# A change to a kernel

A Trainium2 kernel in raw Bass. Each change is traced through the code before it is run; then its result is given, and at the end why.

## The inputs

From the reference program:

~~~python
D_MODEL = 1024
BATCH = 1
SEQ = 256
DEPTH = 2
N_META = 16
CHUNK = 128
PAD = CHUNK - N_META
EPS = 1e-6
NEG_INF = -1e30
D_FF = 2816
FOX_HEADS = 8
FOX_DIM = 64
FOX_W = FOX_HEADS * FOX_DIM
GDN_HEADS = 4
GDN_DK = 128
GDN_DV = 128
GDN_CONV = 4
GDN_QKW = GDN_HEADS * GDN_DK
GDN_VW = GDN_HEADS * GDN_DV
GDN_QKV = 2 * GDN_QKW + GDN_VW
HYB_SIZES = (FOX_W, FOX_W, FOX_W, FOX_HEADS, GDN_QKV, GDN_HEADS, GDN_HEADS, GDN_VW)
HYB_IN = 3 * FOX_W + FOX_HEADS + GDN_QKV + 2 * GDN_HEADS + GDN_VW
MIX_W = FOX_W + GDN_VW
RWKV_HEAD = 64
RWKV_HEADS = D_MODEL // RWKV_HEAD
RWKV_DECAY_LORA = 64
RWKV_A_LORA = 64
RWKV_GATE_LORA = 160
RWKV_GN_EPS = 64e-5
_first_inputs = first_inputs
_narrow_inputs = first_inputs
ATTN_HEADS = 8
HEAD_DIM = 64
ATTN_W = ATTN_HEADS * 2 * HEAD_DIM
Q_BLOCK = 128
LRU_W = D_MODEL
LRU_BLOCKS = 8
LRU_BW = LRU_W // LRU_BLOCKS
LRU_C = 8.0
CONV_W = 4
N_BRANCH = 2
IN_COLS = 3 * ATTN_W + 2 * LRU_W + N_BRANCH * D_MODEL
PEER_HEADS = 8
N_KEYS = 128
def setup_inputs(seed=0):
    out = dict(first_inputs(seed))
    for name, value in second_inputs(seed + 1).items():
        if name != "x":
            out[name + "_2"] = value
    return out
def setup_inputs(seed=0):
    import zlib
    import numpy as np
    out = dict(_drawn_inputs(seed))
    spreads = {}
    factors = {'lambda_qk_2': 3.553,
     'subln_g_2': 29.877,
     'conv_b_2': 6.587,
     'gate_a_b_2': 23.674,
     'gate_x_b_2': 22.879}
    for name, (base, spread) in spreads.items():
        noise = np.random.default_rng([zlib.crc32(name.encode()), seed]).standard_normal(out[name].shape)
        drawn = base * np.exp(spread * noise) if base else spread * noise
        out[name] = __import__('jax').numpy.asarray(drawn.astype(out[name].dtype))
    for name, factor in factors.items():
        out[name] = (out[name] * factor).astype(out[name].dtype)
    return out
~~~

## The kernel

This version passes the check below. Parts that the changes do not touch are left out, as marked.

~~~python
import itertools
import math
from collections import namedtuple
from contextlib import ExitStack, contextmanager
import numpy as np
import concourse.bass as bass
from concourse import mybir
F32 = mybir.dt.float32
U32 = mybir.dt.uint32
ALU = mybir.AluOpType
ACT = mybir.ActivationFunctionType
AX = mybir.AxisListType.X
P = 128
D = 1024
KD = D // P
SEQ = 256
META = 16
T = SEQ + META
FF = 2816
KF = FF // P
EPS = 1e-6
# ... lines 22 to 24 left out
RWKV_H, RWKV_N = 16, 64
RWKV_PAIRS = RWKV_H // 2
GN_EPS = 64e-5
C = 64
NC = -(-T // C)
TP = NC * C
LEVELS = 6
TOK_TILES = [(0, P), (P, P), (2 * P, T - 2 * P)]
NEG = -1e30
REGION = 5632
SLOT = REGION // 2
def named(**items):
    return namedtuple("Named", items)(**items)
# ... lines 38 to 43 left out
VEC, NV = columns([
# ... lines 45 to 55 left out
NKEPT = CONST["ones64"][0]
def constant(cst, name, rows=slice(None), first=0, n=None):
    kept, early = cst
# ... lines 59 to 86 left out
    for name, first, heads, wide, value in (("sel", ROW_F, FOX_H, P, -8.0), ("sel_g64", ROW_A, GDN_H, C, 1.0),
                                            ("sel", ROW_A, GDN_H, P, 1.0), ("sel", ROW_B, GDN_H, P, 1.0),
                                            ("spread_one", 0, KD, P, 1.0), ("spread_two", 0, 2 * KD, P // 2, 1.0)):
# ... lines 90 to 112 left out
        sems = {n: ctx.enter_context(nc.semaphore(n)) for n in ("act_step", "dve_step", "pool_step") + names}
# ... lines 114 to 121 left out
class Weights:
    def __init__(self, nc, ctx):
        self.ring = ctx.enter_context(nc.sbuf_tensor("weight_ring", [P, 2 * REGION], F32))
        self.landed = [[ctx.enter_context(nc.semaphore(f"weights_landed_{r}{s}")) for s in range(2)] for r in range(2)]
    def slot(self, region, s, wide):
        at = region * REGION + s * SLOT
        return self.ring[:, at:at + wide]
    def first(self, eng, region, tile, wide):
# ... lines 130 to 136 left out
def vec(ctx_vec, name, first=0, n=None):
    at, wide = VEC[name]
    return ctx_vec[:, at + first:at + first + (wide if n is None else n)]
def square_tile(act, S, x, norm, m, done, cols):
    if m >= 2:
        act.wait_ge(S.summed, m - 1)
    to = norm.sums if m == 0 else norm.squares[:, m % 2, :]
# ... lines 144 to 152 left out
def norm_act(act, S, rs, bank):
    act.wait_ge(S.square_sum, 1)
    act.activation(rs, bank, ACT.Sqrt, bias=EPS, scale=1.0 / D).then_inc(S.root, 1)
# ... lines 156 to 158 left out
def head_sums(pe, cst, src, tiles, heads_per_tile, out, done):
    rows = KD * heads_per_tile
    for m in range(tiles):
        pick = constant(cst, ("pick_one", "pick_two")[heads_per_tile - 1], first=rows - heads_per_tile * (m + 1), n=rows)
        mm = pe.matmul(out[0:rows, :], pick, src[:, m, :], start=(m == 0), stop=(m == tiles - 1))
    mm.then_inc(done, 1)
def spread_head(pe, cst, rows, m, heads_per_tile, out):
    n = KD * heads_per_tile
    spread = constant(cst, ("spread_one", "spread_two")[heads_per_tile - 1], slice(0, n), m * P, P)
    return pe.matmul(out, spread, rows[0:n, :], start=True, stop=True)
NORM = ("square_sum", "root")
NEXT_NORM = ("squares", "summed", "scaled")
def gemm_pe(pe, w, region, count, halves, rhs, banks, ready, free, ktiles=KD, hidden=None):
    with pe.Fori(0, count // 2) as i:
        for s in range(2):
            pe.wait_ge(w.landed[region][s], 16 * (i + 1))
            wt = w.slot(region, s, halves * ktiles * P).rearrange("p (h k m) -> p h k m", h=halves, k=ktiles)
            for h in range(halves):
                pe.wait_ge(free, (2 * i + s) * halves + h + 1)
                for k in range(ktiles):
                    if hidden is not None and s == h == 0:
                        pe.wait_ge(hidden, k + 3)
                    mm = pe.matmul(banks[s * halves + h], wt[:, h, k, :], rhs[:, k, :],
                                   start=(k == 0), stop=(k == ktiles - 1))
                mm.then_inc(ready, 1)
def first_block(nc, a, w, x, xn, norm, late_const, cst, vcs, psum, psum_all):
    def const(name, rows=slice(None), first=0, n=None):
        return constant(cst, name, rows, first, n)
    ones, ident, ones64 = const("ones"), const("ident"), const("ones64")
    def pair_tiles(name, *lead):
        return lambda i: a[name][(*lead, i)]
    W2 = 2 * KD * P
    plan = [
        (pair_tiles("ffn_in", 0), W2), (pair_tiles("ffn_out", 0), FF),
# ... lines 193 to 199 stand in the diff
        w.rest(sp, g % 2, *plan[g], count, tile_ready, per)
        if cleared is not None:
            for sem in w.landed[cleared]:
                sp.sem_clear(sem)
# ... lines 204 to 210 stand in the diff
            rs = norm.rs[:, cols]
            with phase(nc, *NORM, *NEXT_NORM, "tile_ready", "bank_free", "gate_ready", "hidden_ready", "out_ready", "out_free", "consts",
                       shared=w.landed[(g + 1) % 2]) as (block, S):
                @block.sync
                def _(sp):
                    load_rest(sp, g, KF, S.tile_ready, 2, cleared=None)
                    load_rest(sp, g + 1, KD, S.out_ready, 1, cleared=g % 2)
                    if g == 0:
                        sp.wait_ge(late_const, 16 * 2)
                @block.tensor
                def _(pe):
                    norm_pe(pe, S, ones, norm, banks[7], cols)
                    gemm_pe(pe, w, g % 2, KF, 2, xn[:, :, cols], banks[0:4], S.tile_ready, S.bank_free)
# ... lines 224 to 229 stand in the diff
                            act.wait_ge(S.bank_free, 4 + 4 * i + 2 * s + 1)
                            act.activation(gate[:, s, :], gate[:, s, :], ACT.Silu).then_inc(S.gate_ready, 1)
                    squares_act(act, S, S.out_free, 2, cols)
                @block.vector
                def _(dve):
                    step = Steps(dve, S.dve_step)
                    dve.sem_inc(S.bank_free, 4)
                    dve.sem_inc(S.out_free, 2)
                    dve.sem_inc(S.hidden_ready, 2)
                    norm_dve(dve, S, step, rs)
                    with dve.Fori(0, KF // 2) as i:
                        for s in range(2):
                            up = hid[:, 2 * i + s, :]
                            dve.wait_ge(S.tile_ready, 4 * i + 2 * s + 1)
                            dve.wait_ge(S.hidden_ready, 2 * i + s + 1)
                            dve.tensor_tensor(gate[:, s, :], banks[2 * s], rs, ALU.mult).then_inc(S.bank_free, 1)
                            dve.wait_ge(S.tile_ready, 4 * i + 2 * s + 2)
                            dve.tensor_tensor(up, banks[2 * s + 1], rs, ALU.mult).then_inc(S.bank_free, 1)
                            dve.wait_ge(S.bank_free, 4 + 4 * i + 2 * s + 2)
                            dve.wait_ge(S.gate_ready, 2 * i + s + 1)
                            dve.tensor_tensor(up, up, gate[:, s, :], ALU.mult).then_inc(S.hidden_ready, 1)
                    add_back(dve, S, 0.5, banks[4:6], S.out_ready, S.out_free, cols, gain)
    def add_back(dve, S, scale, banks, ready, free, cols, gain):
        n = len(banks)
        for m in range(KD):
            dve.wait_ge(ready, m + 1)
            dve.scalar_tensor_tensor(out=x[:, m, cols], in0=banks[m % n], scalar=scale, in1=x[:, m, cols],
                                     op0=ALU.mult, op1=ALU.add).then_inc(free, 1)
            if gain is not None:
                dve.wait_ge(free, n + m + 1)
                dve.tensor_scalar(xn[:, m, cols], x[:, m, cols], gain[:, m:m + 1], None, ALU.mult).then_inc(S.scaled, 1)
# ... lines 261 to 276 left out
    def solve_pe(pe, S, c, groups, b, banks_of):
        def products(s, out, left, right, done):
            first = stream_columns(groups, s).start
# ... lines 280 to 302 left out
    def solve_dve(dve, S, step, c, groups, b, banks_of, beside=None):
# ... lines 304 to 335 left out
        sb = lambda k, shape: cx.enter_context(nc.sbuf_tensor(f"{name}_{k}", shape, F32))
        return named(NT=sb("NT", [P, n])[:, :], NL=sb("NL", [P, LEVELS, n]) if NL is None else NL[:, 0:LEVELS * n].rearrange("p (l n) -> p l n", l=LEVELS), X=sb("X", [P, n]), XT=sb("XT", [P, n]), Y=Y[:, 0:n])
    def hybrid(g):
        banks = [b[:, 0:T] for b in psum]
        NZ = 24
        PADC = CONV - 1
        with ExitStack() as cx:
# ... lines 343 to 345 left out
            rows = sb("rows", [P, TP])
            mixed = sb("mixed", [P, KD, T])
            cum = sb("cum", [64, TP])
# ... lines 349 to 353 left out
            with ExitStack() as c1:
                conv = c1.enter_context(nc.sbuf_tensor("conv_out", [P, 12, T], F32))
                wv = c1.enter_context(nc.sbuf_tensor("wv", [P, KD, 512], F32))
# ... lines 357 to 360 left out
                with phase(nc, *NORM, "tile_ready", "bank_free", "side_weights", "v_ready", "v_read", "rows_ready", "conv_ready", "silu_ready", "held",
                           "token_sums", "token_root", shared=w.landed[g % 2]) as (block, S):
                    @block.sync
                    def _(sp):
                        load_rest(sp, g, NZ // 2, S.tile_ready, 2)
# ... lines 366 to 705 left out
            with ExitStack() as c6:
# ... lines 707 to 713 left out
                with phase(nc, "forgets", "forgets_in", "biased", "fox_scores", "added", "shifted", "exps", "probs", "turned", "turned_in", "fox_out", "fox_read") as (block, S):
# ... lines 715 to 756 left out
                    def _(dve):
# ... lines 758 to 763 left out
                        def bias(n):
# ... lines 765 to 794 left out
                    def _(act):
                        def exps(u):
# ... lines 797 to 801 left out
                            last.then_inc(S.exps, 1)
                        for h in range(FOX_H):
                            act.wait_ge(S.forgets, h + 1)
                            act.activation(plain[:, h, :], psum[4 + h % 4][:, 0:T], ACT.Copy).then_inc(S.forgets_in, 1)
# ... lines 806 to 818 left out
            with phase(nc, *NEXT_NORM, "tile_ready", "bank_free", shared=w.landed[(g + 1) % 2]) as (block, S):
                @block.sync
                def _(sp):
                    load_rest(sp, g + 1, KD // 2, S.tile_ready, 2)
                @block.tensor
                def _(pe):
                    gemm_pe(pe, w, (g + 1) % 2, KD // 2, 2, mixed, banks[0:4], S.tile_ready, S.bank_free)
                @block.scalar
                def _(act):
                    squares_act(act, S, S.bank_free, 4, whole)
                @block.vector
# ... lines 830 to 1029 stand in the diff
                    G = RWKV_PAIRS
                    arc = sb("arc", [P, G, 2 * C], c4)
                    dup = {n: sb(f"{n}_dup", [P, G, 2, C], c4) for n in "bkv"}
                    tok = {n: sb(f"{n}_tok", [P, G, C], c4) for n in "bkv"}
                    rb, ak, rk = (sb(n, [P, G * C], c4) for n in ("arb_t", "aak_t", "ark_t"))
                    rhs, U, state, scaled = (sb(n, [P, G, C], c4) for n in ("rw_rhs", "rw_u", "rw_state", "rw_scaled"))
                    fac = sb("rw_fac", [P, 2, KD], c4)
# ... lines 1037 to 1041 left out
                    with phase(nc, *SOLVE, "dve_held", "chunk_in", "scores", "scores_read", "turned", "turned_in", "rhs_product", "rhs_ready", "u_product",
# ... lines 1043 to 1090 left out
                        def _(act):
                            with act.Fori(0, NC) as c:
                                for n, name in enumerate("bkv"):
                                    act.wait_ge(S.turned, 3 * c + n + 1)
                                    src = two(4 + 2 * (n % 2))
# ... lines 1096 to 1143 left out
                with phase(nc, "sums", "centred", "y_squares", "variances", "y_root", "y_inverse", "y_spread") as (block, S):
# ... lines 1145 to 1154 left out
                    def _(act):
                        act.wait_ge(S.centred, 1)
                        act.activation(sq[:, :, :], yt[:, :, tail], ACT.Square).then_inc(S.y_squares, 1)
                        act.wait_ge(S.variances, 1)
                        act.activation(inverse, tail_banks[7][0:RWKV_H, :], ACT.Sqrt, bias=GN_EPS, scale=1.0 / RWKV_N).then_inc(S.y_root, 1)
                    @block.vector
                    def _(dve):
                        step = Steps(dve, S.dve_step)
                        dve.wait_ge(S.sums, KD)
# ... lines 1164 to 1167 left out
                        dve.reciprocal(inverse, inverse).then_inc(S.y_inverse, 1)
# ... lines 1169 to 1178 left out
                with phase(nc, *NEXT_NORM, "tile_ready", "bank_free", shared=w.landed[(g + 3) % 2]) as (block, S):
                    @block.sync
                    def _(sp):
                        load_rest(sp, g + 3, KD // 2, S.tile_ready, 2)
                    @block.tensor
                    def _(pe):
                        gemm_pe(pe, w, (g + 3) % 2, KD // 2, 2, yt[:, :, tail], tail_banks[0:4], S.tile_ready, S.bank_free)
                    @block.scalar
                    def _(act):
                        squares_act(act, S, S.bank_free, 4, tail)
                    @block.vector
                    def _(dve):
                        dve.sem_inc(S.bank_free, 4)
                        add_back(dve, S, 1.0, tail_banks[0:4], S.tile_ready, S.bank_free, tail, vec(vcs, "ffn_norm", 3 * KD, KD))
# ... lines 1193 to 1200 stand in the diff
        @block.scalar
        def _(act):
            norm_act(act, S, rs, psum[7][:, 0:T - META])
        @block.tensor
        def _(pe):
            norm_pe(pe, S, ones, norm, psum[7][:, 0:T - META], tail)
        @block.vector
        def _(dve):
            step = Steps(dve, S.dve_step)
            gain = vec(vcs, "final_norm")
# ... lines 1211 to 1222 left out
PH, NKEYS, TOPK = 8, 128, 16
# ... lines 1224 to 1231 left out
def constants2():
# ... lines 1233 to 1236 left out
    bias = np.where(rel[:, None, :] >= 0, -8.0 * slopes[None, :, None] * rel[:, None, :], 8 * NEG)
# ... lines 1238 to 1243 left out
def second_block(nc, a, w, h, spare, cst, psum, psum_all):
    with ExitStack() as ctx:
        vcs = ctx.enter_context(nc.sbuf_tensor("vec2_sb", [P, NV2], F32))
# ... lines 1247 to 1251 left out
        banks = [b[:, 0:T2] for b in psum]
        W2 = 2 * KD * P
        def const(name):
            return constant(cst, name)
        def vec2(name, first=0, n=None):
# ... lines 1257 to 1294 left out
        with nc.Fori(0, DEPTH) as l:
            tile = {n: (lambda i, n=n: a[n][l, i]) for n in ("w_in2", "br_attn", "br_lru", "w_out2", "peer_q")}
            with ExitStack() as mixer:
# ... lines 1298 to 1306 left out
                with nc.sbuf_tensor("wv2", [P, KD, D], F32) as wv:
                    with phase(nc, "tile_ready", "bank_free", "vectors", "v_weights", "v_ready", "soft_exp", "soft_log", "lam_sums", "lam_exp",
                               "constants", shared=w.landed[0]) as (block, S):
                        @block.sync
                        def _(sp):
                            sp.dma_start(vcs[:, :], a["vec2"][l]).then_inc(S.vectors, 16)
                            w.first(sp, 0, tile["w_in2"], W2)
                            w.rest(sp, 0, tile["w_in2"], W2, NQK // 2, S.tile_ready, 2)
                            w.first(sp, 1, late_tile, W2)
# ... lines 1316 to 1387 left out
                        def _(sp):
                            w.rest(sp, 1, late_tile, W2, (NZ - NQK) // 2, S.late_ready, 1)
                            w.first(sp, 0, tile["br_attn"], W2)
# ... lines 1391 to 1508 left out
                        def _(sp):
                            sp.dma_start(wg[:, :, :, :], a["lru_w"][l]).then_inc(S.gate_weights, 16)
                            w.rest(sp, 0, tile["br_attn"], W2, KD // 2, S.branch_ready, 2)
                            w.first(sp, 1, tile["br_lru"], W2)
# ... lines 1513 to 1585 left out
                    with phase(nc, "tile_ready", "bank_free", shared=w.landed[region]) as (block, S):
                        @block.sync
                        def _(sp):
                            w.rest(sp, region, tile[name], W2, KD // 2, S.tile_ready, 2)
                            w.first(sp, 1 - region, tile[nxt], W2)
                        @block.tensor
                        def _(pe):
                            gemm_pe(pe, w, region, KD // 2, 2, src, banks[0:4], S.tile_ready, S.bank_free)
# ... lines 1594 to 1642 left out
                    def _(sp):
                        sp.dma_start(keys[:, :, :], a["sub_keys"][l]).then_inc(S.keys_in, 16)
                        w.rest(sp, 1, tile["peer_q"], W2, PH, S.query_ready, 1)
                        sp.wait_ge(S.keys_in, 16)
# ... lines 1647 to 1873 left out
def tiles_of(wt, halves=1):
# ... lines 1875 to 1885 left out
    rows = np.zeros((D, 96), hyb.dtype)
    rows[:, ROW_F:ROW_F + 8], rows[:, ROW_A:ROW_A + 4], rows[:, ROW_B:ROW_B + 4] = ff, ga, gb
    bias, alog = np.zeros((P, 1), hyb.dtype), np.zeros((P, 1), hyb.dtype)
# ... lines 1889 to 1909 left out
        "rwkv_r": tiles_of(f("rwkv_w_r")[0], 2), "rwkv_k": tiles_of(f("rwkv_w_k")[0], 2),
        "rwkv_v": tiles_of(f("rwkv_w_v")[0], 2), "rwkv_o": tiles_of(f("rwkv_w_o")[0], 2),
# ... lines 1912 to 1946 left out
        xn = ctx.enter_context(nc.sbuf_tensor("xn", [P, KD, T], F32))
        kept = ctx.enter_context(nc.sbuf_tensor("cst", [P, NKEPT], F32))
# ... lines 1949 to 1954 left out
            vcs = sb("vcs", [P, NV])[:, :]
# ... lines 1956 to 1970 left out
                def _(act):
                    act.dma_start(vcs, a["vec"]).then_inc(S.vec_in, 16)
                    act.wait_ge(S.x_in, 16 * 2)
                    for m in range(KD):
                        square_tile(act, S, x, norm, m, S.squares, whole)
                    act.wait_ge(S.vec_in, 16)
# ... lines 1977 to 1991 left out
            def _(sp):
                sp.dma_start(out, h).then_inc(S.stored, 16)
                sp.wait_ge(S.stored, 16)
# ... lines 1995 to 2009 left out
~~~

## The check

Each version is built for the chip and then run in the instruction-level simulator with its race detector on. The run must end, and the outputs must be finite and agree with the reference within bounds. A version can fail by a data race, a semaphore race, a deadlock, NaN or inf, wrong values, a read of memory that it has not written, or a refusal by the build. The simulator fills memory that was never written with NaN and refuses most reads of bytes that still belong to an earlier tile.

## Change 1, to the kernel above

~~~diff
--- before.py
+++ after.py
@@ -193,7 +193,7 @@
         (pair_tiles("hyb_in"), W2), (pair_tiles("hyb_out"), W2),
         (pair_tiles("ffn_in", 1), W2), (pair_tiles("ffn_out", 1), FF),
         (pair_tiles("ffn_in", 2), W2), (pair_tiles("ffn_out", 2), FF),
-        (pair_tiles("rwkv_r"), W2), (pair_tiles("rwkv_k"), W2), (pair_tiles("rwkv_v"), W2), (pair_tiles("rwkv_o"), W2),
+        (pair_tiles("rwkv_k"), W2), (pair_tiles("rwkv_v"), W2), (pair_tiles("rwkv_r"), W2), (pair_tiles("rwkv_o"), W2),
         (pair_tiles("ffn_in", 3), W2), (pair_tiles("ffn_out", 3), FF),
     ]
     def load_rest(sp, g, count, tile_ready, per, cleared=None):
@@ -204,7 +204,7 @@
         if g + 1 < len(plan):
             w.first(sp, (g + 1) % 2, *plan[g + 1])
     whole, tail = slice(0, T), slice(META, T)
-    def ffn(g, n, cols, gain):
+    def ffn(g, n, cols, gain, side_loads=()):
         wide = cols.stop - cols.start
         with nc.sbuf_tensor(f"hidden_{n}", [P, KF, wide], F32) as hid, nc.sbuf_tensor(f"gate_{n}", [P, 2, wide], F32) as gate:
             banks = [b[:, 0:wide] for b in psum]
@@ -224,6 +224,8 @@
                     gemm_pe(pe, w, (g + 1) % 2, KD, 1, hid, banks[4:6], S.out_ready, S.out_free, KF, hidden=S.hidden_ready)
                 @block.scalar
                 def _(act):
+                    for to, name in side_loads:
+                        act.dma_start(to, a[name]).then_inc(lora_in, 16)
                     norm_act(act, S, rs, banks[7])
                     with act.Fori(0, KF // 2) as i:
                         for s in range(2):
@@ -830,200 +832,234 @@
                 def _(dve):
                     dve.sem_inc(S.bank_free, 4)
                     add_back(dve, S, 1.0, banks[0:4], S.tile_ready, S.bank_free, whole, vec(vcs, "ffn_norm", KD, KD))
-    def rwkv(g):
+    rwkv_keep = named(**{n: [P, KD, T] for n in ("gate", "bonus")}, **{n: [P, KD, TP] for n in ("r", "k", "v", "a", "kk")},
+                      decay_end=[P, KD, NC], decay_mid=[P, KD, NC])
+    def lora_weights(kept):
+        flat = lambda t: t[:, :, :].rearrange("p m t -> p (m t)")
+        k, v, gate = flat(kept.k), flat(kept.v), flat(kept.gate)
+        rows = lambda t, n: t.rearrange("p (k m) -> p k m", m=n)
+        return named(w1=rows(v[:, 0:512], 64), g2=v[:, 512:1536], g2b=v[0:32, 1536:2560], a1=rows(k[:, 0:512], 64),
+                     w2a2=rows(k[0:64, 512:2560], D), g1=rows(gate[:, 0:KD * 160], 160))
+    def rwkv(g, kept, lora):
         banks = [b[:, 0:T] for b in psum]
         MU_R, MU_W, MU_K, MU_V, MU_A, MU_G = range(6)
+        FALL = math.exp(-0.5)
         with ExitStack() as cx:
             sb = lambda n, shape, where=cx: where.enter_context(nc.sbuf_tensor(n, shape, F32))
-            gate = sb("rw_gate", [P, KD, T])
-            bonus = sb("bonus", [P, KD, T])
-            r, k, v, a_, kk = (sb(n, [P, KD, TP]) for n in ("rw_r", "rw_k", "rw_v", "rw_a", "rw_kk"))
-            decay_end = sb("decay_end", [P, KD, NC])
-            decay_mid = sb("decay_mid", [P, KD, NC])
+            gate, bonus, r, k, v, a_, kk, decay_end, decay_mid = kept
             with ExitStack() as c0:
                 cum = sb("rw_cum", [P, KD, TP], c0)
                 xx = sb("xx", [P, KD, T], c0)
-                mix = [sb("mix_a", [P, KD, T], c0), sb("mix_b", [P, KD, T], c0)]
-                def mix_dve(dve, which, dst):
-                    mu = vec(vcs, "mu", which * KD, KD)
-                    for m in range(KD):
-                        last = dve.scalar_tensor_tensor(out=dst[:, m, :], in0=xx[:, m, :], scalar=mu[:, m:m + 1], in1=xn[:, m, :],
-                                                        op0=ALU.mult, op1=ALU.add)
-                    return last
-                with phase(nc, *NORM) as (block, S):
-                    @block.scalar
-                    def _(act):
-                        norm_act(act, S, norm.rs[:, :], banks[7])
+                mix_a, mix_b = sb("mix_a", [P, KD, T], c0), sb("mix_b", [P, KD, T], c0)
+                hw = bonus[0:64, 0:2, :]
+                temp = norm.squares
+                hg = temp[:, 0, :], temp[0:32, 1, :]
+                ring = norm.sums[:, :], norm.rs[:, :]
+                DECAY_OUT, RATE_OUT, GATE_IN, GATE_OUT, KK_SUM, RK_SUM, SIDE = 2, 10, 18, 20, 28, 36, 36
+                side_bank = lambda n: banks[4 + n % 4]
+                with phase(nc, *NORM, "mixed_w", "mixed_a", "mixed_k", "mixed_g", "mixed_v", "mixed_r", "side", "side_read", "k_ready", "k_free",
+                           "v_ready", "v_free", "r_ready", "r_free", "cum_ready", "exps", "grown_read", "kk_raw", "kk_squares", "kk_root", "kk_done",
+                           "rk_ready", "rk_sums", "rk_read", shared=(*w.landed[g % 2], lora_in)) as (block, S):
+                    @block.sync
+                    def _(sp):
+                        load_rest(sp, g, KD // 2, S.k_ready, 2)
+                        load_rest(sp, g + 1, KD // 2, S.v_ready, 2)
+                        load_rest(sp, g + 2, KD // 2, S.r_ready, 2, cleared=(g + 1) % 2)
                     @block.tensor
                     def _(pe):
+                        def side_free(n):
+                            if n >= 4:
+                                pe.wait_ge(S.side_read, n - 3)
+                        def project(which, m, src, mixed, ready):
+                            region = (g + which) % 2
+                            if m % 2 == 0:
+                                pe.wait_ge(w.landed[region][m // 2 % 2], 16 * (which // 2 * 2 + m // 4 + 1))
+                            wt = w.slot(region, m // 2 % 2, W2).rearrange("p (h k m) -> p h k m", h=2, k=KD)
+                            for q in range(KD):
+                                if m == 0:
+                                    pe.wait_ge(mixed, q + 1)
+                                mm = pe.matmul(banks[m % 4], wt[:, m % 2, q, :], src[:, q, :], start=(q == 0), stop=(q == KD - 1))
+                            mm.then_inc(ready, 1)
+                        def sum_bonus(m):
+                            if m >= 4:
+                                pe.wait_ge(S.rk_read, m - 3)
+                            else:
+                                side_free(RK_SUM + m)
+                            pe.wait_ge(S.rk_ready, m + 1)
+                            pe.matmul(side_bank(RK_SUM + m), ones64, bonus[:, m, :], start=True, stop=True).then_inc(S.rk_sums, 1)
                         norm_pe(pe, S, ones, norm, banks[7], whole)
+                        pe.wait_ge(lora_in, 16 * len(lora))
+                        for n, (wt, src, mixed) in enumerate(((lora.w1, mix_a, S.mixed_w), (lora.a1, mix_b, S.mixed_a))):
+                            for q in range(KD):
+                                pe.wait_ge(mixed, q + 1)
+                                mm = pe.matmul(side_bank(n)[0:64, :], wt[:, q, :], src[:, q, :], start=(q == 0), stop=(q == KD - 1))
+                            mm.then_inc(S.side, 1)
+                        for which, first in enumerate((DECAY_OUT, RATE_OUT)):
+                            for m in range(KD):
+                                if m == 0:
+                                    pe.wait_ge(S.side_read, which + 1)
+                                side_free(first + m)
+                                pe.matmul(side_bank(first + m), lora.w2a2[:, which, m * P:(m + 1) * P], hw[:, which, :], start=True, stop=True).then_inc(S.side, 1)
+                        for m in range(KD):
+                            if m >= 4:
+                                pe.wait_ge(S.k_free, m - 3)
+                            project(0, m, mix_a, S.mixed_k, S.k_ready)
+                        for n, (m0, mn) in enumerate(((0, P), (P, 32))):
+                            side_free(GATE_IN + n)
+                            for q in range(KD):
+                                pe.wait_ge(S.mixed_g, q + 1)
+                                mm = pe.matmul(side_bank(GATE_IN + n)[0:mn, :], lora.g1[:, q, m0:m0 + mn], mix_b[:, q, :], start=(q == 0), stop=(q == KD - 1))
+                            mm.then_inc(S.side, 1)
+                        pe.wait_ge(S.side_read, GATE_OUT)
+                        for m in range(KD):
+                            side_free(GATE_OUT + m)
+                            pe.matmul(side_bank(GATE_OUT + m), lora.g2[:, m * P:(m + 1) * P], hg[0], start=True, stop=False)
+                            pe.matmul(side_bank(GATE_OUT + m), lora.g2b[:, m * P:(m + 1) * P], hg[1], start=False, stop=True).then_inc(S.side, 1)
+                        for m in range(KD):
+                            if m >= 4:
+                                pe.wait_ge(S.v_free, m - 3)
+                            else:
+                                pe.wait_ge(S.k_free, m + 5)
+                            project(1, m, mix_a, S.mixed_v, S.v_ready)
+                            side_free(KK_SUM + m)
+                            pe.wait_ge(S.kk_squares, m + 1)
+                            pe.matmul(side_bank(KK_SUM + m), ones64, temp[:, m % 2, :], start=True, stop=True).then_inc(S.side, 1)
+                        for m in range(KD):
+                            if m >= 4:
+                                pe.wait_ge(S.r_free, m - 3)
+                            else:
+                                pe.wait_ge(S.v_free, m + 5)
+                            project(2, m, mix_b, S.mixed_r, S.r_ready)
+                            if m:
+                                sum_bonus(m - 1)
+                        sum_bonus(KD - 1)
                     @block.vector
                     def _(dve):
                         step = Steps(dve, S.dve_step)
+                        def blend(which, dst, mixed):
+                            mu = vec(vcs, "mu", which * KD, KD)
+                            for m in range(KD):
+                                dve.scalar_tensor_tensor(out=dst[:, m, :], in0=xx[:, m, :], scalar=mu[:, m:m + 1], in1=xn[:, m, :],
+                                                         op0=ALU.mult, op1=ALU.add).then_inc(mixed, 1)
+                        def sum_decay(ms):
+                            chunks = lambda t: t[:, ms, :].rearrange("p m (c i) -> p (m c) i", i=C)
+                            flat = lambda t: t[:, ms, :].rearrange("p m c -> p (m c)").unsqueeze(2)
+                            for m in range(ms.start, ms.stop):
+                                dve.wait_ge(S.side_read, DECAY_OUT + m + 1)
+                                last = dve.tensor_tensor_scan(r[:, m, :], const("reset_all"), cum[:, m, :], 0.0, ALU.mult, ALU.add)
+                            step(last)
+                            step(dve.tensor_copy(flat(decay_mid), chunks(r)[:, :, C // 2 - 1:C // 2]))
+                            step(dve.tensor_tensor(chunks(r), chunks(r), flat(decay_mid).to_broadcast([P, (ms.stop - ms.start) * NC, C]), ALU.subtract))
+                            dve.tensor_copy(flat(decay_end), chunks(r)[:, :, C - 1:C])
+                            step(dve.tensor_tensor(cum[:, ms, :], r[:, ms, :], cum[:, ms, :], ALU.subtract))
+                            dve.sem_inc(S.cum_ready, 1)
+                        def take_key(m):
+                            dve.wait_ge(S.k_ready, m + 1)
+                            dve.wait_ge(S.side_read, RATE_OUT + m + 1)
+                            dve.tensor_scalar(kk[:, m, 0:T], banks[m % 4], vec(vcs, "k_k", m, 1), None, ALU.mult).then_inc(S.kk_raw, 1)
+                            step(dve.tensor_scalar(temp[:, m % 2, :], a_[:, m, 0:T], -1.0, vec(vcs, "k_a", m, 1), ALU.add, ALU.mult))
+                            dve.scalar_tensor_tensor(out=k[:, m, 0:T], in0=temp[:, m % 2, :], scalar=1.0, in1=banks[m % 4], op0=ALU.add, op1=ALU.mult).then_inc(S.k_free, 1)
+                            dve.wait_ge(S.exps, m + 1)
+                            dve.tensor_tensor(a_[:, m, 0:T], a_[:, m, 0:T], ring[m % 2], ALU.mult)
+                            dve.wait_ge(S.k_free, m + 1)
+                            step(dve.tensor_scalar(bonus[:, m, :], k[:, m, 0:T], vec(vcs, "r_k", m, 1), None, ALU.mult))
+                            dve.tensor_tensor(k[:, m, 0:T], k[:, m, 0:T], ring[m % 2], ALU.mult).then_inc(S.grown_read, 1)
+                        def take_bonus(m):
+                            dve.wait_ge(S.rk_sums, m + 1)
+                            dve.tensor_tensor(bonus[:, m, :], side_bank(RK_SUM + m), v[:, m, 0:T], ALU.mult).then_inc(S.rk_read, 1)
                         norm_dve(dve, S, step, norm.rs[:, :])
                         gain = vec(vcs, "mix_norm", KD, KD)
                         for m in range(KD):
                             last = dve.scalar_tensor_tensor(out=xn[:, m, :], in0=x[:, m, :], scalar=gain[:, m:m + 1], in1=norm.rs[:, :],
                                                             op0=ALU.mult, op1=ALU.mult)
                         step(last)
-                        dve.tensor_tensor(xx[:, :, 1:T], xn[:, :, 0:T - 1], xn[:, :, 1:T], ALU.subtract)
                         dve.tensor_scalar(xx[:, :, 0:1], xn[:, :, 0:1], -1.0, None, ALU.mult)
-                        for t in (r, k, v, a_, kk, cum):
+                        step(dve.tensor_tensor(xx[:, :, 1:T], xn[:, :, 0:T - 1], xn[:, :, 1:T], ALU.subtract))
+                        blend(MU_W, mix_a, S.mixed_w)
+                        blend(MU_A, mix_b, S.mixed_a)
+                        for t in (a_, kk, cum):
                             last = dve.memset(t[:, :, T:TP], 0.0)
                         step(last)
-                        step(mix_dve(dve, MU_R, mix[0]))
-                with ExitStack() as c1:
-                    w1 = norm.squares[:, :, :].rearrange("p n t -> p (n t)")[:, 0:KD * 64].rearrange("p (k m) -> p k m", k=KD)
-                    a1 = sb("a1", [P, KD, 64], c1)
-                    g1 = sb("g1", [P, KD, 160], c1)
-                    w2a2 = sb("w2a2", [64, 2, D], c1)
-                    g2 = sb("g2", [P, D], c1)
-                    g2b = bonus[0:32, 4:8, :].rearrange("p m t -> p (m t)")[:, 0:D]
-                    loads = ((w1, "rwkv_w1"), (a1[:, :, :], "rwkv_a1"), (g1[:, :, :], "rwkv_g1"), (w2a2[:, :, :], "rwkv_w2a2"),
-                             (g2[:, :], "rwkv_g2a"), (g2b, "rwkv_g2b"))
-                    for n, (dst, which) in enumerate(((r, MU_K), (k, MU_V), (v, MU_W))):
-                        src, nxt = mix[n % 2], mix[(n + 1) % 2]
-                        with phase(nc, "tile_ready", "bank_free", "lora_loads", shared=w.landed[(g + n) % 2]) as (block, S):
-                            @block.sync
-                            def _(sp):
-                                load_rest(sp, g + n, KD // 2, S.tile_ready, 2)
-                            @block.scalar
-                            def _(act):
-                                mine = loads[2 * n:2 * n + 2]
-                                act.wait_ge(S.tile_ready, 2)
-                                for to, name in mine:
-                                    act.dma_start(to, a[name]).then_inc(S.lora_loads, 16)
-                                act.wait_ge(S.lora_loads, 16 * len(mine))
-                            @block.tensor
-                            def _(pe):
-                                gemm_pe(pe, w, (g + n) % 2, KD // 2, 2, src, banks[0:4], S.tile_ready, S.bank_free)
-                            @block.vector
-                            def _(dve):
-                                dve.sem_inc(S.bank_free, 4)
-                                step = Steps(dve, S.dve_step)
-                                step(mix_dve(dve, which, nxt))
-                                with dve.Fori(0, KD // 4) as i:
-                                    for b in range(4):
-                                        dve.wait_ge(S.tile_ready, 4 * i + b + 1)
-                                        dve.tensor_copy(dst[:, 4 * i + b, 0:T], banks[b]).then_inc(S.bank_free, 1)
-                    hw, hg = bonus[0:64, 0:2, :], bonus[:, 2:4, :]
-                    with phase(nc, "hidden", "hidden_in", "mixed_a", "mixed_g", "out_tile", "out_read", "kk_raw") as (block, S):
-                        @block.tensor
-                        def _(pe):
-                            src = (mix[1], mix[0], mix[1])
-                            for n, (wt, m0, mn) in enumerate(((w1, 0, 64), (a1, 0, 64), (g1, 0, P), (g1, P, 32))):
-                                if n == 1:
-                                    pe.wait_ge(S.mixed_a, 1)
-                                if n == 2:
-                                    pe.wait_ge(S.mixed_g, 1)
-                                for q in range(KD):
-                                    mm = pe.matmul(banks[n][0:mn, :], wt[:, q, m0:m0 + mn], src[min(n, 2)][:, q, :], start=(q == 0), stop=(q == KD - 1))
-                                mm.then_inc(S.hidden, 1)
-                            for n in range(3 * KD):
-                                which, m = n // KD, n % KD
-                                if m == 0:
-                                    pe.wait_ge(S.hidden_in, (1, 2, 4)[which])
-                                if n >= 4:
-                                    pe.wait_ge(S.out_read, n - 3)
-                                ms = slice(m * P, (m + 1) * P)
-                                o = banks[4 + n % 4]
-                                if which < 2:
-                                    mm = pe.matmul(o, w2a2[:, which, ms], hw[:, which, :], start=True, stop=True)
-                                else:
-                                    pe.matmul(o, g2[:, ms], hg[:, 0, :], start=True, stop=False)
-                                    mm = pe.matmul(o, g2b[:, ms], hg[0:32, 1, :], start=False, stop=True)
-                                mm.then_inc(S.out_tile, 1)
-                        @block.vector
-                        def _(dve):
-                            mix_dve(dve, MU_A, mix[0]).then_inc(S.mixed_a, 1)
-                            dve.wait_ge(S.hidden, 1)
-                            mix_dve(dve, MU_G, mix[1]).then_inc(S.mixed_g, 1)
+                        dve.wait_ge(S.side, 1)
+                        blend(MU_K, mix_a, S.mixed_k)
+                        sum_decay(slice(0, 4))
+                        sum_decay(slice(4, 8))
+                        dve.wait_ge(S.side, 2)
+                        blend(MU_G, mix_b, S.mixed_g)
+                        dve.wait_ge(S.k_ready, 1)
+                        step(dve.memset(k[:, :, T:TP], 0.0))
+                        for m in range(KD):
+                            take_key(m)
+                        dve.wait_ge(S.k_ready, KD)
+                        blend(MU_V, mix_a, S.mixed_v)
+                        dve.wait_ge(S.side, GATE_OUT)
+                        blend(MU_R, mix_b, S.mixed_r)
+                        dve.wait_ge(S.grown_read, KD)
+                        for m in range(KD):
+                            dve.wait_ge(S.kk_root, m + 1)
+                            if m == 0:
+                                dve.memset(v[:, :, T:TP], 0.0)
+                                step(dve.memset(r[:, :, T:TP], 0.0))
+                            step(dve.reciprocal(ring[m % 2], ring[m % 2]))
+                            step(dve.tensor_tensor(kk[:, m, 0:T], kk[:, m, 0:T], ring[m % 2], ALU.mult))
+                            dve.sem_inc(S.kk_done, 1)
+                            step(dve.tensor_tensor(a_[:, m, 0:T], a_[:, m, 0:T], kk[:, m, 0:T], ALU.mult))
+                            last = dve.scalar_tensor_tensor(out=kk[:, m, 0:T], in0=kk[:, m, 0:T], scalar=-1.0, in1=cum[:, m, 0:T], op0=ALU.mult, op1=ALU.mult)
+                        step(last)
+                        for m in range(KD):
+                            dve.wait_ge(S.r_ready, m + 1)
+                            dve.tensor_tensor(bonus[:, m, :], banks[m % 4], bonus[:, m, :], ALU.mult).then_inc(S.rk_ready, 1)
+                            dve.tensor_tensor(r[:, m, 0:T], banks[m % 4], r[:, m, 0:T], ALU.mult).then_inc(S.r_free, 1)
+                            if m:
+                                take_bonus(m - 1)
+                        take_bonus(KD - 1)
+                        dve.wait_ge(S.rk_read, KD)
+                        dve.wait_ge(S.r_free, KD)
+                    @block.scalar
+                    def _(act):
+                        step = Steps(act, S.act_step)
+                        norm_act(act, S, norm.rs[:, :], banks[7])
+                        for n, f in enumerate((ACT.Tanh, ACT.Copy)):
+                            act.wait_ge(S.side, n + 1)
+                            act.activation(hw[:, n, :], side_bank(n)[0:64, :], f).then_inc(S.side_read, 1)
+                        for first, to, bias in ((DECAY_OUT, cum, "w0"), (RATE_OUT, a_, "a0")):
                             for m in range(KD):
-                                last = dve.tensor_scalar(kk[:, m, 0:T], k[:, m, 0:T], vec(vcs, "k_k", m, 1), None, ALU.mult)
-                            last.then_inc(S.kk_raw, 1)
-                            dve.wait_ge(S.kk_raw, 1)
-                        @block.scalar
-                        def _(act):
-                            for n, (o, f) in enumerate(((hw[:, 0, :], ACT.Tanh), (hw[:, 1, :], ACT.Copy), (hg[:, 0, :], ACT.Sigmoid), (hg[0:32, 1, :], ACT.Sigmoid))):
-                                act.wait_ge(S.hidden, n + 1)
-                                act.activation(o, banks[n][0:o.shape[0], :], f).then_inc(S.hidden_in, 1)
-                            for n in range(3 * KD):
-                                which, m = n // KD, n % KD
-                                act.wait_ge(S.out_tile, n + 1)
-                                o = (cum[:, m, 0:T], a_[:, m, 0:T], gate[:, m, :])[which]
-                                if which < 2:
-                                    act.activation(o, banks[4 + n % 4], ACT.Sigmoid, bias=vec(vcs, ("w0", "a0")[which], m, 1)).then_inc(S.out_read, 1)
-                                else:
-                                    act.activation(o, banks[4 + n % 4], ACT.Copy).then_inc(S.out_read, 1)
-                with ExitStack() as c2:
-                    tmp = sb("rw_tmp", [P, KD, TP], c2)
-                    with phase(nc, "kk_squares", "kk_sums", "kk_root", "kk_inverse", "kk_spread", "rk_ready", "rk_sums", "rk_read", "log_ready", "grown", "shifted", "exps") as (block, S):
-                        @block.vector
-                        def _(dve):
-                            step = Steps(dve, S.dve_step)
-                            for m in range(KD):
-                                last = dve.tensor_scalar(tmp[:, m, 0:T], a_[:, m, 0:T], -1.0, vec(vcs, "k_a", m, 1), ALU.add, ALU.mult)
-                            step(last)
-                            step(dve.scalar_tensor_tensor(out=k[:, :, 0:T], in0=tmp[:, :, 0:T], scalar=1.0, in1=k[:, :, 0:T], op0=ALU.add, op1=ALU.mult))
-                            for m in range(KD):
-                                last = dve.scalar_tensor_tensor(out=tmp[:, m, 0:T], in0=r[:, m, 0:T], scalar=vec(vcs, "r_k", m, 1), in1=k[:, m, 0:T],
-                                                                op0=ALU.mult, op1=ALU.mult)
-                            last.then_inc(S.rk_ready, 1)
-                            dve.wait_ge(S.kk_root, 1)
-                            dve.reciprocal(mix[1][0:RWKV_H, 0, :], mix[1][0:RWKV_H, 0, :]).then_inc(S.kk_inverse, 1)
-                            for m in range(KD):
-                                dve.wait_ge(S.rk_sums, m + 1)
-                                dve.tensor_tensor(bonus[:, m, :], banks[m], v[:, m, 0:T], ALU.mult).then_inc(S.rk_read, 1)
-                            for m in range(KD):
-                                dve.wait_ge(S.kk_spread, m + 1)
-                                last = dve.tensor_tensor(kk[:, m, 0:T], banks[m], kk[:, m, 0:T], ALU.mult)
-                            step(last)
-                            step(dve.tensor_tensor(a_[:, :, 0:T], a_[:, :, 0:T], kk[:, :, 0:T], ALU.mult))
-                            step(dve.tensor_scalar(tmp[:, :, :], cum[:, :, :], -math.exp(-0.5), None, ALU.mult))
-                            for m in range(KD):
-                                last = dve.tensor_tensor_scan(cum[:, m, :], const("reset_all"), tmp[:, m, :], 0.0, ALU.mult, ALU.add)
-                            step(last)
-                            chunks = lambda t: t[:, :, :].rearrange("p m (c i) -> p (m c) i", i=C)
-                            mid = chunks(cum)[:, :, C // 2 - 1:C // 2]
-                            flat = lambda t: t[:, :, :].rearrange("p m c -> p (m c)").unsqueeze(2)
-                            step(dve.tensor_copy(flat(decay_mid), mid))
-                            step(dve.tensor_tensor(chunks(cum), chunks(cum), flat(decay_mid).to_broadcast([P, KD * NC, C]), ALU.subtract))
-                            step(dve.tensor_copy(flat(decay_end), chunks(cum)[:, :, C - 1:C]))
-                            dve.tensor_tensor(tmp[:, :, :], cum[:, :, :], tmp[:, :, :], ALU.subtract).then_inc(S.shifted, 1)
-                            dve.wait_ge(S.exps, 1)
-                            step(dve.scalar_tensor_tensor(out=kk[:, :, :], in0=kk[:, :, :], scalar=-1.0, in1=tmp[:, :, :], op0=ALU.mult, op1=ALU.mult))
-                            dve.sem_inc(S.grown, 1)
-                            dve.wait_ge(S.exps, 2)
-                            dve.tensor_tensor(a_[:, :, :], a_[:, :, :], tmp[:, :, :], ALU.mult)
-                            step(dve.tensor_tensor(k[:, :, :], k[:, :, :], tmp[:, :, :], ALU.mult))
-                            dve.wait_ge(S.exps, 3)
-                            step(dve.tensor_tensor(r[:, :, :], r[:, :, :], cum[:, :, :], ALU.mult))
-                        @block.scalar
-                        def _(act):
-                            act.activation(mix[0][:, :, :], kk[:, :, 0:T], ACT.Square).then_inc(S.kk_squares, 1)
-                            act.wait_ge(S.kk_sums, 1)
-                            act.activation(mix[1][0:RWKV_H, 0, :], banks[7][0:RWKV_H, :], ACT.Sqrt, bias=EPS).then_inc(S.kk_root, 1)
-                            act.wait_ge(S.shifted, 1)
-                            act.activation(decay_mid[:, :, :], decay_mid[:, :, :], ACT.Exp)
-                            act.activation(decay_end[:, :, :], decay_end[:, :, :], ACT.Exp)
-                            act.activation(tmp[:, :, :], tmp[:, :, :], ACT.Exp).then_inc(S.exps, 1)
-                            act.wait_ge(S.grown, 1)
-                            act.activation(tmp[:, :, :], cum[:, :, :], ACT.Exp, scale=-1.0).then_inc(S.exps, 1)
-                            act.wait_ge(S.exps, 2)
-                            act.activation(cum[:, :, :], cum[:, :, :], ACT.Exp).then_inc(S.exps, 1)
-                        @block.tensor
-                        def _(pe):
-                            pe.wait_ge(S.kk_squares, 1)
-                            head_sums(pe, cst, mix[0], KD, 2, banks[7], S.kk_sums)
-                            pe.wait_ge(S.rk_ready, 1)
-                            for m in range(KD):
-                                if m == 7:
-                                    pe.wait_ge(S.kk_root, 1)
-                                pe.matmul(banks[m], ones64, tmp[:, m, 0:T], start=True, stop=True).then_inc(S.rk_sums, 1)
-                            pe.wait_ge(S.kk_inverse, 1)
-                            for m in range(KD):
-                                pe.wait_ge(S.rk_read, m + 1)
-                                spread_head(pe, cst, mix[1][:, 0, :], m, 2, banks[m]).then_inc(S.kk_spread, 1)
+                                act.wait_ge(S.side, first + m + 1)
+                                act.activation(to[:, m, 0:T], side_bank(first + m), ACT.Sigmoid, bias=vec(vcs, bias, m, 1)).then_inc(S.side_read, 1)
+                        for m in range(KD):
+                            act.wait_ge(S.cum_ready, m // 4 + 1)
+                            if m >= 2:
+                                act.wait_ge(S.grown_read, m - 1)
+                            step(act.activation(ring[m % 2], r[:, m, 0:T], ACT.Exp, scale=FALL))
+                            act.activation(cum[:, m, 0:T], cum[:, m, 0:T], ACT.Exp, scale=-FALL)
+                            act.activation(r[:, m, 0:T], r[:, m, 0:T], ACT.Exp, scale=-FALL).then_inc(S.exps, 1)
+                        act.activation(decay_mid[:, :, :], decay_mid[:, :, :], ACT.Exp, scale=-FALL)
+                        act.activation(decay_end[:, :, :], decay_end[:, :, :], ACT.Exp, scale=-FALL)
+                        act.wait_ge(S.k_free, KD)
+                        for n in range(2):
+                            act.wait_ge(S.side, GATE_IN + n + 1)
+                            act.activation(hg[n], side_bank(GATE_IN + n)[0:hg[n].shape[0], :], ACT.Sigmoid).then_inc(S.side_read, 1)
+                        for m in range(KD):
+                            act.wait_ge(S.side, GATE_OUT + m + 1)
+                            act.activation(gate[:, m, :], side_bank(GATE_OUT + m), ACT.Copy).then_inc(S.side_read, 1)
+                        def square_key(m):
+                            if m >= 2:
+                                act.wait_ge(S.side, KK_SUM + m - 1)
+                            act.wait_ge(S.kk_raw, m + 1)
+                            act.activation(temp[:, m % 2, :], kk[:, m, 0:T], ACT.Square).then_inc(S.kk_squares, 1)
+                        square_key(0)
+                        act.wait_ge(S.grown_read, KD)
+                        for m in range(KD):
+                            act.wait_ge(S.v_ready, m + 1)
+                            act.activation(v[:, m, 0:T], banks[m % 4], ACT.Copy).then_inc(S.v_free, 1)
+                            if m + 1 < KD:
+                                square_key(m + 1)
+                            act.wait_ge(S.side, KK_SUM + m + 1)
+                            if m >= 2:
+                                act.wait_ge(S.kk_done, m - 1)
+                            act.activation(ring[m % 2], side_bank(KK_SUM + m), ACT.Sqrt, bias=EPS).then_inc(S.kk_root, 1)
+                            act.sem_inc(S.side_read, 1)
+                        act.wait_ge(S.v_free, KD)
             with ExitStack() as c3:
                 yt = v
                 with ExitStack() as c4:
@@ -1193,8 +1229,13 @@
     ffn(0, 0, whole, vec(vcs, "mix_norm", 0, KD))
     hybrid(2)
     ffn(4, 1, whole, vec(vcs, "ffn_norm", 2 * KD, KD))
-    ffn(6, 2, whole, None)
-    rwkv(8)
+    with ExitStack() as late:
+        kept = type(rwkv_keep)(*(late.enter_context(nc.sbuf_tensor(f"rw_{n}", shape, F32)) for n, shape in zip(rwkv_keep._fields, rwkv_keep)))
+        lora_in = late.enter_context(nc.semaphore("lora_in"))
+        lora = lora_weights(kept)
+        ffn(6, 2, whole, None, ((lora.w1, "rwkv_w1"), (lora.a1, "rwkv_a1"), (lora.g1, "rwkv_g1"), (lora.w2a2, "rwkv_w2a2"),
+                                (lora.g2, "rwkv_g2a"), (lora.g2b, "rwkv_g2b")))
+        rwkv(8, kept, lora)
     ffn(12, 3, tail, None)
     rs = norm.rs[:, tail]
     with phase(nc, *NORM) as (block, S):
~~~

### Trace

1. The hunks in order.
- `plan`: the RWKV weights go k, v, r, o at entries 8, 9, 10, 11, so regions 0, 1, 0, 1.
- `ffn` gains `side_loads`, DMAs issued from ScalarE that add 16 each to `lora_in`.
- `rwkv_keep` and `lora_weights`: nine kept tensors, with six weight views laid over `k`, `v` and `gate`.
- `rwkv`: the norm, three projection phases, the LoRA phase and the decay phase become one phase. Banks 0-3 carry projections and 4-7 carry "side" products. `temp`, `ring`, `hw` and `hg` alias `norm.squares`, `norm.sums`/`norm.rs` and `bonus`.
- Call site: kept tensors and `lora_in` are allocated before `ffn(6, ...)`.

2. Views. `k` and `v` hold 8*320 = 2560 floats and `gate` holds 8*272 = 2176. In `v`: w1 0:512, g2 512:1536, g2b 1536:2560. In `k`: a1 0:512, w2a2 512:2560 = 2*1024. In `gate`: g1 needs 1280. None overlap. `lora` has six fields, and `pe.wait_ge(lora_in, 16 * len(lora))` is 96, the full count of six DMAs. A shared DMA semaphore is risky for partial waits, as the Trainium skill's DMA page says; this wait is for the total.

3. Space. Kept tensors take 2*8704 + 5*10240 + 2*160 = 68928 B. In `ffn(6)`, hidden and gate add 23936 + 2176, giving 95040. In `rwkv`, cum, xx and two mixes add 36352, giving 105280. The old first stage had that plus 19456 of LoRA tensors, so the peak falls. Field order matches the unpacking `gate, bonus, r, k, v, a_, kk, decay_end, decay_mid = kept`.

4. Weight ring. Does the shared region 0 count correctly for k and then r? For `which=0`, slot 0 is awaited at 16 and 32; for `which=2`, `which // 2 * 2` adds 2, so 48 and 64. `load_rest(sp, g + 1, ...)` clears nothing, so landed[0] continues from 32. The first r tiles enter region 0 after the rest of v, whose waits use `v_ready`, a signal PE gives after all of k. `cleared=(g + 1) % 2` clears landed[1] after the rest of r has used `r_ready`, past every v wait. The first o tiles then count from zero. Landed[0] and `lora_in` are in `shared`; the phase body is left out, but ffn's pattern (one region cleared inside, the other shared) has the same division.

5. Side numbering. Hidden products raise `side` to 2, decay to 10, rate to 18, gate-in to 20, gate-out to 28, kk to 36. `side_free(n)` waits `side_read >= n-3`, which is use n-4 of the same bank having been read. n=4 waits 1; n=20 waits 17; n=35 waits 32. Bank 7 first returns as n=3 after `side_read` 1, behind ScalarE's norm read.

6. Suspicion: `act.sem_inc(S.side_read, 1)` follows the Sqrt without a wait. The Trainium skill's PSUM page warns that such an increment is no completion signal. Can PE overwrite the bank under the Sqrt? For kk product m>=4, PE also waits `kk_squares >= m+1`. That square is issued after Sqrt(m-4), and ScalarE is strict FIFO, so the old read is over. For RK_SUM 0-3, PE waits `rk_ready`, which VectorE raises only after `kk_root` has reached 8. Both uses of the bare increment close. The earlier 28 counts have landed too: `side` 29 needed `kk_squares` 1, issued after the gate copies.

7. Projection banks. k m=4 waits `k_free` 1, raised by the second of two reads. v m=0..3 waits `k_free` 5..8; v m=4 waits `v_free` 1. r m=0..3 waits `v_free` 5..8; r m=4 waits `r_free` 1, raised after both bank reads. No bank has two readers at once.

8. Mixes. mix_a takes K after `side` 1, V after `k_ready` 8. mix_b takes G after `side` 2, R after `side` 20, when both gate-in products are complete. PE waits per tile with `q + 1`.

9. LoRA bytes overwritten? `k` tails and values are written after `k_ready` 1, and PE's a1 and w2a2 reads are earlier in order. `gate` is written after `side` 21, past g1. `v` is written after `v_ready`, past g2 and g2b; its tail memset follows `kk_root` 1. `bonus[:, 0]` and `[:, 1]` cover `hw`, but `take_key` runs after `k_ready`. `hg` in `temp` is written after `k_free` 8, and `square_key(0)` follows `side` 28.

10. Ring. ScalarE rewrites slot m%2 for exp at m=2 after `grown_read` 1 and at m=7 after 6, the read at m-2. For Sqrt, `grown_read` 8 covers m=0 and 1; m=2 waits `kk_done` 1, issued after a stepped multiply. `norm.rs` as ring[1] is free since VectorE passed its stepped xn writes before `cum_ready`.

11. Decay arithmetic. `r` holds the inclusive sum of sigmoids less the middle, `cum` the exclusive one. `scale=-FALL` on both reproduces the old log-decay; ring uses `+FALL`, the old `scale=-1.0` of the scaled sum. The exp into ring is stepped before `r` is overwritten. `decay_mid` and `decay_end` are exponentiated after `cum_ready` 2. Tails of a_, kk, cum are zeroed first; k, v, r tails later, and `r`'s scratch tail is replaced with zero. Every product then stays on 0:T.

12. Key arithmetic. k = bank*(1+(a-1)*k_a); bonus takes that k times r_k before k is multiplied by the growth, then r's bank before r's decay. This equals the old product. `ones64` already made unscaled head sums for bonus, so sqrt(sum + EPS) broadcast over the head matches pick, reciprocal and spread. `a_` gets growth, then normalized kk; the sign and `cum` go into kk afterwards.

13. Is there a cycle? VectorE needs `exps` m+1; ScalarE at m needs `grown_read` m-1, the key two earlier. PE's k m needs `k_free` m-3. ScalarE waits `k_free` 8 before the gates while PE reaches gate-in needing only `k_free` 4 and mixed_g, already given. PE kk m needs `kk_squares` m+1, sent after v copy m-1. ScalarE at m=2 needs `kk_done` 1, and VectorE by then needs only `side` 20 and `kk_root` 1. In the r loop PE projects m, then sums m-1; VectorE's iteration m needs `r_ready` m+1 and `rk_sums` m. At sum m=4 `rk_read` 1 came from iteration 1. No cycle.

14. Visibility of v in `take_bonus`: VectorE never waits `v_free`, but `kk_root` 8 follows v copy 7 on ScalarE's FIFO. `bonus` is overwritten only after `rk_sums`.

15. The riskiest new access is the side bank released by a bare `sem_inc`, closed by `pe.wait_ge(S.kk_squares, m + 1)` and by `rk_ready` behind `kk_root`. Nothing traced fails; what remains open is only the unprinted bodies of `phase` and `w.rest`. The forecast is a pass.

Verdict before the run: it passes the check (chance of passing: 82 in 100).

### Result

The version passed the check. It also gave the right result on a Trainium2 chip.

## Why change 1 passed

A near version failed with a semaphore race:

~~~text
SemaphoreRace: PE (I-4218) waits for semaphore $100 weights_landed_00 >= 16 but is not ordered after SP (I-3881) (cleared it to 0), which can make it false again: on hardware the wait may pass before that, after it, or never.
~~~

From that version to this one:

~~~diff
--- before.py
+++ after.py
@@ -864,5 +864,5 @@
                     def _(sp):
                         load_rest(sp, g, KD // 2, S.k_ready, 2)
-                        load_rest(sp, g + 1, KD // 2, S.v_ready, 2, cleared=g % 2)
+                        load_rest(sp, g + 1, KD // 2, S.v_ready, 2)
                         load_rest(sp, g + 2, KD // 2, S.r_ready, 2, cleared=(g + 1) % 2)
                     @block.tensor
@@ -874,5 +874,5 @@
                             region = (g + which) % 2
                             if m % 2 == 0:
-                                pe.wait_ge(w.landed[region][m // 2 % 2], 16 * (m // 4 + 1))
+                                pe.wait_ge(w.landed[region][m // 2 % 2], 16 * (which // 2 * 2 + m // 4 + 1))
                             wt = w.slot(region, m // 2 % 2, W2).rearrange("p (h k m) -> p h k m", h=2, k=KD)
                             for q in range(KD):
~~~

The place most easily broken is weight region 0, filled twice in the fused phase: plan entry `g` (k), then `g + 2` (r). After k, each slot's `weights_landed_0*` stands at 32.

The near version passed `cleared=g % 2` to the middle `load_rest` and had PE wait for `16 * (m // 4 + 1)`. For r that is 16, then 32, values k's leftover 32 already satisfies. SP clears after `w.rest` for v, and no printed wait holds PE until that clear. The message says this of `weights_landed_00 >= 16`: PE "is not ordered after SP (I-3881) (cleared it to 0)". PE could pass on the stale count and read weights that had not landed. That the wait named is r's first is likely; the message gives only the semaphore and value.

Here the middle clear is gone and the wait is `16 * (which // 2 * 2 + m // 4 + 1)`. It gives 16 and 32 for k, 48 and 64 for r. The count only rises, so 48 can be met only by r's own load. Region 1 is used once inside the phase and cleared by the last `load_rest`, after SP's waits on `r_ready`, which PE raises after all v waits. The rule comes from the message: a wait must be ordered against a clear that can make it false again. The bodies of `w.rest` and `phase` are left out.

The trace in hindsight. Step 4 decided it: no clear on region 0 between k and r, and r waits of 48 and 64. It did not name the race that a clear would bring; step 15 ranks another access riskiest. Step 3: "so the peak falls" is not shown. It compares the first stage only; the printed `c4` tensors add 36928 B to the kept ones, already more than the first stage's 36352, and others there are left out. Step 13: "needing only `k_free` 4 and mixed_g" omits `side_free`, which asks `side_read` 15 and 16; "needs only `side` 20 and `kk_root` 1" omits `k_ready` 8 and `grown_read` 8. All are reachable. Step 14: "`bonus` is overwritten only after `rk_sums`" is false; the multiply that raises `rk_ready` also overwrites it, before the sum. Step 15: "only the unprinted bodies of `phase` and `w.rest`" omits `Steps`, `norm_pe` and `norm_dve`, on which steps 5, 10 and 11 lean. The simulator and chip runs leave no failure shown from these.

To carry over. When phases are fused so that one weight region is refilled inside a phase, check that each reader's wait on its landed semaphore is ordered after any clear of the earlier load's count, with any later clear ordered after that wait, or that the count runs on and the later waits ask for values the earlier load cannot reach.
